# A change to a kernel

A Trainium2 kernel in raw Bass. Each change is traced through the code before it is run; then its result is given, and at the end why.

## The inputs

From the reference program:

~~~python
D_MODEL = 1024
BATCH = 1
SEQ = 1024
DEPTH = 1
CHUNK = 64
Q_BLOCK = 128
SB_HEAD_DIM = 64
SB_WIDTH = D_MODEL // 2
SB_HEADS = SB_WIDTH // SB_HEAD_DIM
GLA_HEADS = 4
GLA_K_WIDTH = D_MODEL // 4
GLA_V_WIDTH = D_MODEL // 2
GLA_KEY_DIM = GLA_K_WIDTH // GLA_HEADS
GLA_VAL_DIM = GLA_V_WIDTH // GLA_HEADS
GLA_RANK = 16
GLA_GATE_TEMP = 16.0
N_BRANCH = 2
EPS = 1e-6
IN_SPLITS = (SB_WIDTH, SB_WIDTH, SB_WIDTH, SB_WIDTH,
             GLA_K_WIDTH, GLA_K_WIDTH, GLA_V_WIDTH, GLA_V_WIDTH,
             GLA_RANK,
             D_MODEL, D_MODEL)
N_IN = 4 * SB_WIDTH + 2 * GLA_K_WIDTH + 2 * GLA_V_WIDTH + GLA_RANK + N_BRANCH * D_MODEL
kernel_name = "stickbreak_gla_gated_hybrid"
_drawn_inputs = setup_inputs
def setup_inputs(seed: int = 0) -> dict:
    key = jax.random.key(seed)
    ks = jax.random.split(key, 12)
    f32 = jnp.float32
    x = jax.random.normal(ks[0], (BATCH, SEQ, D_MODEL), f32)
    g_pre = 1.0 + 0.02 * jax.random.normal(ks[1], (DEPTH, D_MODEL), f32)
    w_in = jax.random.normal(ks[2], (DEPTH, D_MODEL, N_IN), f32) * D_MODEL ** -0.5
    b_gate = 0.01 * jax.random.normal(ks[3], (DEPTH, N_BRANCH * D_MODEL), f32)
    w_alpha_up = jax.random.normal(ks[4], (DEPTH, GLA_RANK, GLA_K_WIDTH), f32) * GLA_RANK ** -0.5
    b_alpha_up = 0.01 * jax.random.normal(ks[5], (DEPTH, GLA_K_WIDTH), f32)
    g_gla_norm = 1.0 + 0.02 * jax.random.normal(ks[6], (DEPTH, GLA_VAL_DIM), f32)
    w_o_sb = jax.random.normal(ks[7], (DEPTH, SB_WIDTH, D_MODEL), f32) * SB_WIDTH ** -0.5
    w_o_gla = jax.random.normal(ks[8], (DEPTH, GLA_V_WIDTH, D_MODEL), f32) * GLA_V_WIDTH ** -0.5
    w_out = jax.random.normal(ks[9], (DEPTH, D_MODEL, D_MODEL), f32) * D_MODEL ** -0.5
    g_final = 1.0 + 0.02 * jax.random.normal(ks[10], (D_MODEL,), f32)
    return {"x": x, "g_pre": g_pre, "w_in": w_in, "b_gate": b_gate,
            "w_alpha_up": w_alpha_up, "b_alpha_up": b_alpha_up, "g_gla_norm": g_gla_norm,
            "w_o_sb": w_o_sb, "w_o_gla": w_o_gla, "w_out": w_out, "g_final": g_final}
def setup_inputs(seed=0):
    import zlib
    import numpy as np
    out = dict(_drawn_inputs(seed))
    spreads = {}
    factors = {'g_pre': 3.721,
     'b_gate': 28.864,
     'b_alpha_up': 24.25,
     'g_gla_norm': 23.582,
     'g_final': 8.487}
    for name, (base, spread) in spreads.items():
        noise = np.random.default_rng([zlib.crc32(name.encode()), seed]).standard_normal(out[name].shape)
        drawn = base * np.exp(spread * noise) if base else spread * noise
        out[name] = __import__('jax').numpy.asarray(drawn.astype(out[name].dtype))
    for name, factor in factors.items():
        out[name] = (out[name] * factor).astype(out[name].dtype)
    return out
~~~

## The kernel

This version passes the check below. Parts that the changes do not touch are left out, as marked.

~~~python
from contextlib import ExitStack
import concourse.bass as bass
from concourse import mybir
ALU = mybir.AluOpType
ACT = mybir.ActivationFunctionType
F32 = mybir.dt.float32
F32R = mybir.dt.float32r
BF16 = mybir.dt.bfloat16
I32 = mybir.dt.int32
P = 128
HALF = 512
NEG = -1.0e30
EPS = 1e-6
D = 1024
SEQ = 1024
SBW = D // 2
HD = 64
GKW = D // 4
GVW = D // 2
DV = 128
CH = 64
RANK = 16
KT = D // P
ST = SEQ // P
# ... lines 25 to 38 left out
STACK_STEPS = (9, 14)
SECOND_STEPS = (1, 3)
# ... lines 41 to 43 left out
    steps, at = [], 0
# ... lines 45 to 50 left out
    for step in range(STEPS):
        if step in (1, 2):
# ... lines 53 to 92 left out
NP = 7
PROD_BANK = (0, 1, 2, 3, 0, 2, 3)
# ... lines 95 to 100 stand in the diff
    numbers, at = {}, 0
    for ev in gla_events():
# ... lines 103 to 105 left out
        elif ev[0] == "sc":
# ... lines 107 to 109 left out
TURN = turn_numbers()
ROUNDS = plan_rounds()
RPP = len(ROUNDS)
R0 = 2 * KT
LAST_ROUND = {r[2]: n for n, r in enumerate(ROUNDS) if r[0] == "w"}
def stickbreak_gla_hybrid(nc, x, g_pre, w_in, b_gate, w_alpha_up, b_alpha_up, g_gla_norm,
                          w_o_sb, w_o_gla, w_out, g_final, out):
    x_rows = x[0].rearrange("(t p) d -> t p d", p=P)
    out_rows = out[0].rearrange("(t p) d -> t p d", p=P)
# ... lines 119 to 121 left out
    w_out_v = w_out[0].rearrange("(k p) c -> p k c", p=P)
    with ExitStack() as ctx:
        base = (nc.sbuf_base + 63) // 64 * 64
        K = 1024
        def at(name, kb, shape, dt=F32):
            return nc.alloc_sbuf_tensor_at(name, shape, dt, offset=base + int(kb * K))
# ... lines 128 to 136 left out
        stats = at("stats", 25.75, [P, 64])
        w_up = at("w_up", 27, [P, GKW])
# ... lines 139 to 141 left out
        F = 124
# ... lines 143 to 186 left out
        mT = at("mT", F + 40, [P, KT, SEQ])
# ... lines 188 to 193 left out
        gw_hi = [at(f"gw_hi{j}", kb, [P, 4, P], F32R) for j, kb in enumerate(ITEM_AT)]
        gw_lo = [at(f"gw_lo{j}", kb + 2, [P, 4, P], F32R) for j, kb in enumerate(ITEM_AT)]
# ... lines 196 to 202 left out
        wout_raw = [at(f"wout_raw{c}", kb, [P, 2, HALF]) for c, kb in enumerate(WOUT_AT)]
        wout_hi = [at("wout_hi0", 92, [P, KT, HALF], F32R), at("wout_hi1", 108, [P, KT, HALF], F32R)]
# ... lines 205 to 217 stand in the diff
        tr = [bank("tr0"), bank("tr1")]
        sc = bank("sc", 2)
# ... lines 220 to 226 left out
        ring4 = [sc[:, 0:HALF], sc[:, HALF:2 * HALF], ob[0][:, :], ob[1][:, :]]
        gate_banks = [[pj[0][:, :], pj[1][:, :], tr[0][:, :], tr[1][:, :]], ring4]
        def sem(name):
            return ctx.enter_context(nc.semaphore(name))
# ... lines 231 to 240 left out
        x_normed = sem("x_normed")
# ... lines 242 to 246 left out
        proj_ready = sem("proj_ready")
# ... lines 248 to 256 left out
        tr_ready = sem("tr_ready")
# ... lines 258 to 263 left out
        up_loaded = sem("up_loaded")
# ... lines 265 to 284 left out
        m_ready = sem("m_ready")
# ... lines 286 to 293 left out
        prod_done = sem("prod_done")
        p1_copied = sem("p1_copied")
        comb = sem("comb")
        sig_a = sem("sig_a")
        sig_b = sem("sig_b")
        m_step = sem("m_step")
# ... lines 300 to 302 left out
        wout_loaded = [sem(f"wout_loaded{c}") for c in range(KT)]
        mt_hi = sem("mt_hi")
# ... lines 305 to 310 stand in the diff
        o5_ready = sem("o5_ready")
        o5_free = sem("o5_free")
        ss5 = sem("ss5")
        rstd5 = sem("rstd5")
        y_done = sem("y_done")
        tail_step = sem("tail_step")
        tail_out = sem("tail_out")
        stored = [sem("stored0"), sem("stored1")]
        block = ctx.enter_context(nc.Block())
        N4 = 28
        R3 = R0 + RPP * PAIRS
# ... lines 322 to 333 left out
        def _(sp):
            def load_x(tiles):
                for t in tiles:
                    sp.dma_start(x_t[:, t, :], x_rows[t]).then_inc(x_loaded[t], 16)
            def load(n, col, slot):
                if not isinstance(n, int):
                    col = sp.snap(col)
                if not isinstance(n, int) or n >= 2:
                    sp.wait_ge(lo_done, n - 1)
                sp.dma_start(w_raw[:, slot, :, :], w_in_v[:, :, bass.ds(col, P)])\
                    .then_inc(raw_loaded[slot], 16)
            load_x(range(4))
            load(0, COL_Q, 0)
            load(1, COL_K, 1)
# ... lines 348 to 355 stand in the diff
                for part in (k_hi, k_lo):
                    sp.dma_start(part[e][other, :].bitcast(F32), part[e][own, :].bitcast(F32)).then_inc(twin_done[e], 16)
            def feed(i, col_q, col_k):
                load(4 * i + 6, COL_V + P + P * i, 0)
                twin(1, 4 * i + 4)
                load(4 * i + 7, COL_Z + P + P * i, 1)
# ... lines 362 to 371 stand in the diff
            for n, col in GLA_COL.items():
                load(n, col, n % 2)
# ... lines 374 to 377 left out
            def load_y(n):
                sp.wait_ge(lo_done, n - 1)
                parts = ((0, 0), (0, 1)) if n == 30 else Y_PARTS[n]
                for side, loaded in enumerate((raw_loaded, half_loaded)):
                    u, br = parts[side]
# ... lines 383 to 400 left out
            for n in range(31, Y_LAST + 1):
                if n + 2 <= Y_LAST:
                    load_y(n + 2)
                if n == 36:
                    sp.wait_ge(t_lo, 12)
                    load_graw(0)
                store_y(n)
            sp.wait_ge(item_lo, NP)
            load_graw(1)
            for parity in range(2):
                sp.wait_ge(y_stored[parity], 16 * (Y_BANKS - 4) // 2)
# ... lines 412 to 418 stand in the diff
                sp.wait_ge(item_lo, NP * (v + 1))
                if v + 1 < NP:
# ... lines 421 to 424 left out
                sp.wait_ge(m_step, 3 * v)
                load_back(v)
# ... lines 427 to 453 stand in the diff
            pool.memset(ident_bf[:, :], 0.0).then_inc(const_done, 1)
            pool.memset(mask_neg[:, :], 0.0).then_inc(const_done, 1)
            pool.wait_ge(const_done, 3)
            pool.affine_select(out=ident_bf[:, :], in_=ident_bf[:, :], compare_op=ALU.not_equal, fill=1.0, base=0,
# ... lines 458 to 463 stand in the diff
            pool.memset(sT[:, :, :, :], 0.0).then_inc(const_done, 1)
            pool.wait_ge(const_done, 8)
            pool.affine_select(out=mask8[:, :, :], in_=mask8[:, :, :], compare_op=ALU.is_ge, fill=0.0, base=CH,
                               pattern=[[0, ST], [1, CH]], channel_multiplier=-1).then_inc(const_done, 1)
            pool.wait_ge(const_done, 9)
            pool.affine_select(out=mask8[0:CH, :, :], in_=mask8[0:CH, :, :], compare_op=ALU.is_ge, fill=0.0, base=0,
                               pattern=[[0, ST], [1, CH]], channel_multiplier=-1).then_inc(const_done, 1)
# ... lines 471 to 476 stand in the diff
            pe.wait_ge(vec_loaded, 64)
            pe.transpose(pj[0][:, 0:27], vec_rows[:, :], ident[0:27, 0:27]).then_inc(vec_turned, 1)
            def turn_first(t):
                pe.wait_ge(x_normed, t + 1)
                for k in range(KT - 1):
                    mm = pe.transpose(first7[k][:, P * t:P * t + P], x_t[:, t, P * k:P * k + P], ident[:, :])
                    if t == 3:
                        mm.then_inc(tr_ready, 1)
            def turn_x(rounds):
                for r in rounds:
                    g, k = r // KT, r % KT
                    pe.wait_ge(tr_free, turn_after(r))
                    for t in range(4):
                        if k == 0:
                            pe.wait_ge(x_normed, 4 * g + t + 1)
                        mm = pe.transpose(x_bank(r)[:, P * t:P * t + P],
# ... lines 493 to 749 left out
            def gate_block(v, j):
                bank_of = gate_banks[v % 2][PROD_BANK[j]]
# ... lines 752 to 761 left out
                if v >= 2 and j in (1, 2, 3):
                    pe.wait_ge(comb, 5 * (v - 2) + (1, 4, 5)[j - 1])
                if j == 4:
                    pe.wait_ge(p1_copied, v + 1)
                if j in (5, 6):
                    pe.wait_ge(comb, 5 * v + j - 3)
                pe.wait_ge(item_lo, NP * v + j + 1)
                for k in range(4):
                    for p in range(3):
                        mm = pe.matmul(bank_of, (gw_lo if p == 2 else gw_hi)[j][:, k, :], moving[j][p == 1][:, k, :],
                                       start=(j < 4 and k == 0 and p == 0), stop=(k == 3 and p == 2),
                                       skip_group_check=True)
                mm.then_inc(prod_done, 1)
# ... lines 775 to 801 stand in the diff
            act.sem_inc(gate_free, 2)
            load_small(act)
            act.wait_ge(const_done, 1)
            act.wait_ge(cols_ready, 1)
            act.activation(scratch[:, :], stats[:, 63:64], ACT.Sqrt)
            def row_norms(tiles):
                for t in tiles:
# ... lines 809 to 811 left out
                    act.activation(junk[:, :], x_t[:, t, :], ACT.Square, accum_out=stats[:, t:t + 1])\
                        .then_inc(sq_done, 1)
                    act.wait_ge(sq_done, 2 * t + 1)
                    act.activation(stats[:, 8 + t:9 + t], stats[:, t:t + 1], ACT.Sqrt,
                                   bias=stats[:, 63:64], scale=1.0 / D).then_inc(sq_done, 1)
            def h_high(rounds):
                for r in rounds:
                    g, k = r // KT, r % KT
                    act.wait_ge(tr_ready, r + 1)
                    act.activation(h_hi[:, k, HALF * g:HALF * g + HALF], x_bank(r)[:, :], ACT.Copy,
                                   scale=cols[:, k:k + 1]).then_inc(tr_act, 1)
# ... lines 823 to 836 left out
            def stage_whole(dst, c, h):
                act.wait_ge(proj_ready, c + 1)
                act.wait_ge(proj_free, c)
                lo, mid, hi = HALF * h, HALF * h + 256, HALF * h + HALF
# ... lines 841 to 849 left out
            h_high(range(4))
            high_part(1, 1, 1, None, None)
            h_high(range(4, KT))
            row_norms(range(4, 6))
            act.wait_ge(lr_loaded, 16)
            act.activation(w_lr[:, :, 0:RANK], lr_raw[:, :, :], ACT.Copy).then_inc(lr_split, 1)
            row_norms([6])
            act.wait_ge(raw2_loaded, 16)
            act.activation(w2_hi[:, :, :], w2_raw[:, :, :], ACT.Copy).then_inc(hi_done, 1)
            row_norms([7])
# ... lines 860 to 876 stand in the diff
                act.activation(scratch[:, :], stats[:, 63:64], ACT.Sigmoid)
                for step in range(STEPS):
                    if step < 16:
                        keys = (step % 8 + 1) * P
                        act.wait_ge(scores_ready, 16 * i + step + 1)
                        act.activation(surv[:, step % 2, 0:keys], sc[:, 0:keys], ACT.Sigmoid, scale=-HD ** -0.5)
                        act.activation(beta[:, step % 2, 0:keys], sc[:, 0:keys], ACT.Sigmoid, scale=HD ** -0.5)\
                            .then_inc(sig_done, 1)
                    for n, r in enumerate(ROUNDS):
                        if r[0] == "v" and r[1] == step:
                            act.wait_ge(tr_ready, RPP * i + R0 + n + 1)
# ... lines 888 to 892 left out
                    if step in STACK_STEPS and not last:
                        part = STACK_STEPS.index(step)
# ... lines 895 to 1080 left out
            for v in range(NP):
# ... lines 1082 to 1099 left out
                act.activation(gates2[:, 1, HALF:SEQ], gates2[:, 1, HALF:SEQ], ACT.Sigmoid,
                               bias=cols[:, 17 + v:18 + v]).then_inc(sig_b, 1)
                if v + 1 < NP:
                    high_item(v + 1, 3)
                act.wait_ge(prod_done, NP * v + 5)
                act.activation(gates2[:, 0, 0:HALF], gate_banks[v % 2][0], ACT.Sigmoid,
                               bias=cols[:, 9 + v:10 + v]).then_inc(sig_a, 1)
# ... lines 1107 to 1111 left out
                act.wait_ge(comb, 5 * v + 4)
                act.activation(gates2[:, 0, HALF:SEQ], gates2[:, 0, HALF:SEQ], ACT.Sigmoid,
# ... lines 1114 to 1151 stand in the diff
            dve.sem_inc(o_free, 2)
            dve.memset(stats[:, 63:64], EPS).then_inc(cols_ready, 1)
# ... lines 1154 to 1156 left out
            dve.tensor_tensor_scan(ramp[:, 1, :], ramp[:, 0, :], ramp[:, 0, :], 0.0, ALU.mult, ALU.add)\
# ... lines 1158 to 1177 left out
            def h_low(rounds):
                for r in rounds:
                    g, k = r // KT, r % KT
                    hs = slice(HALF * g, HALF * g + HALF)
                    dve.wait_ge(tr_act, r + 1)
                    dve.scalar_tensor_tensor(out=h_lo[:, k, hs], in0=x_bank(r)[:, :], scalar=cols[:, k:k + 1],
                                             in1=h_hi[:, k, hs].bitcast(F32), op0=ALU.mult, op1=ALU.subtract)\
                        .then_inc(tr_free, 1)
# ... lines 1186 to 1209 left out
            h_low(range(4, KT))
            norm_rows(range(4, 6))
            dve.wait_ge(lr_split, 1)
            dve.tensor_tensor(w_lr[:, :, RANK:2 * RANK], lr_raw[:, :, :], w_lr[:, :, 0:RANK].bitcast(F32),
                              ALU.subtract).then_inc(lr_split, 1)
            norm_rows([6])
            dve.wait_ge(hi_done, 3)
            dve.tensor_tensor(w2_lo[:, :, :], w2_raw[:, :, :], w2_hi[:, :, :].bitcast(F32),
                              ALU.subtract).then_inc(lo_done, 1)
            norm_rows([7])
# ... lines 1220 to 1235 stand in the diff
                for step in range(STEPS):
                    if step < 16:
# ... lines 1238 to 1240 left out
                        dve.tensor_tensor_scan(s[:, ::-1], s[:, ::-1], s[:, ::-1], 1.0, ALU.mult, ALU.bypass)\
                            .then_inc(scan_done, 1)
                        dve.wait_ge(scan_done, 16 * i + step + 1)
                        dve.tensor_tensor(beta[:, step % 2, 0:keys], beta[:, step % 2, 0:keys],
                                          surv[:, step % 2, 1:keys + 1], ALU.mult).then_inc(w_ready, 1)
                    for n, r in enumerate(ROUNDS):
# ... lines 1247 to 1252 left out
                    if step in SECOND_STEPS:
                        part = SECOND_STEPS.index(step)
                        stack(1, part, 4 * i + 2 + part)
                    if step in STACK_STEPS and not last:
                        part = STACK_STEPS.index(step)
# ... lines 1258 to 1520 left out
            for v in range(NP):
# ... lines 1522 to 1558 left out
                dve.wait_ge(prod_done, NP * v + 6)
                dve.tensor_tensor(s_a2, s_b1, banks[2], ALU.add).then_inc(comb, 1)
                if v + 1 == NP:
                    wout_low(4)
                dve.wait_ge(sig_a, 2 * v + 2)
                dve.wait_ge(back_loaded, 32 * v + 32)
                dve.tensor_tensor(mT[:, KT - 2 - v, :], s_a, y_back[:, 0, :], ALU.mult).then_inc(m_step, 1)
# ... lines 1566 to 1575 stand in the diff
                dve.tensor_tensor(s_b[:, hs], s_b[:, hs], y_back[:, 1, hs], ALU.mult).then_inc(m_step, 1)
                dve.wait_ge(m_step, 3 * NP - 2 + done)
                dve.tensor_tensor(mT[:, 0, hs], mT[:, 0, hs], s_b[:, hs], ALU.add).then_inc(m_step, 1)
# ... lines 1579 to 1620 stand in the diff
def kernel(**inputs):
    import numpy as np
# ... lines 1623 to 1626 left out
    for name in _INS:
        a = np.ascontiguousarray(inputs[name])
        arrays[f"in_{name}"] = a
        args.append(nc.dram_tensor(f"in_{name}", a.shape, mybir.dt.from_np(a.dtype), kind="ExternalInput").ap())
    args.append(nc.dram_tensor("out_y", (1, SEQ, D), F32, kind="ExternalOutput").ap())
# ... lines 1632 to 1634 left out
~~~

## The check

Each version is built for the chip and then run in the instruction-level simulator with its race detector on. The run must end, and the outputs must be finite and agree with the reference within bounds. A version can fail by a data race, a semaphore race, a deadlock, NaN or inf, wrong values, a read of memory that it has not written, or a refusal by the build. The simulator fills memory that was never written with NaN and refuses most reads of bytes that still belong to an earlier tile.

## Change 1, to the kernel above

~~~diff
--- before.py
+++ after.py
@@ -95,6 +95,7 @@
 Y_PARTS = {31: ((1, 0), (2, 0)), 32: ((3, 0), (4, 0)), 33: ((5, 0), (6, 0)), 34: ((7, 0), (7, 1)),
            35: ((1, 1), (2, 1)), 36: ((3, 1), (4, 1)), 37: ((5, 1), (6, 1))}
 Y_LAST = 37
+OP_STEPS = 9
 Y_SB_BANKS = 18
 Y_BANKS = 32
 def turn_numbers():
@@ -205,13 +206,26 @@
         wout_lo = [at("wout_lo0", 28, [P, KT, HALF], F32R), at("wout_lo1", 44, [P, KT, HALF], F32R)]
         m_hi = [at("m_hi0", F, [P, KT, P], F32R), at("m_hi1", F + 8, [P, KT, P], F32R)]
         m_lo = [at("m_lo0", F + 4, [P, KT, P], F32R), at("m_lo1", F + 12, [P, KT, P], F32R)]
-        x_res = at("x_res", F + 20, [P, 2, D])
-        y_row = at("y_row", F + 32, [P, 2, D])
-        y_out = at("y_out", 8, [P, 2, D])
+        TW_AT = ((92, 28), (60, 68), (76, 84), (F + 20, F + 32))
+        tw = [[at(f"tw{i}_{part}", kb, [P, 4, HALF], F32R) for part, kb in enumerate(pair)]
+              for i, pair in enumerate(TW_AT)]
+        OUT_AT = (F + 16, F + 28, 0, 4, F, F + 4, F + 8)
+        om_hi = [at(f"om_hi{o}", kb, [P, 4, P], F32R) for o, kb in enumerate(OUT_AT)]
+        om_lo = [at(f"om_lo{o}", kb + 2, [P, 4, P], F32R) for o, kb in enumerate(OUT_AT)]
+        os3 = at("os3", F + 80, [P, 4, P])
+        os2 = at("os2", F + 12, [P, 4, P])
+        o_sum = at("o_sum", F + 14, [P, HALF])
+        x_res = at("x_res", 8, [P, 4, D])
         g_fin = at("g_fin", F + 72, [P, D])
         junk5 = at("junk5", F + 76, [P, D])
         g_fin_row = at("g_fin_row", 4, [1, D])
         y_dram = nc.dram_tensor("y_scratch", (NP, 2, P, SEQ), F32, kind="Internal").ap()
+        w_dram = nc.dram_tensor("w_scratch", (2, 4, P, 4, HALF), F32, kind="Internal").ap()
+        wrow = [at("wrow0", 104, [P, 2, D]), at("wrow1", 112, [P, 2, D])]
+        wsum = [at(f"wsum{k}", kb, [P, 4, HALF]) for k, kb in enumerate((F + 52, F + 68.125, F + 16, F + 52))]
+        wsum_h = [at(f"wsum_h{k}", kb, [P, 4, HALF], F32R) for k, kb in enumerate((F + 8, F + 40, F + 8, 108))]
+        wsum_l = [at(f"wsum_l{k}", kb, [P, 4, HALF], F32R)
+                  for k, kb in enumerate((F + 52, F + 68.125, F + 16, 100))]
         def bank(name, n=1):
             return ctx.enter_context(nc.psum_tensor(name, [P, n * HALF], F32))
         pj = [bank("pj0"), bank("pj1")]
@@ -305,6 +319,18 @@
         mt_lo = sem("mt_lo")
         wout_h = sem("wout_h")
         wout_l = sem("wout_l")
+        wrow_loaded = [sem("wrow_loaded0"), sem("wrow_loaded1")]
+        wsum_done = sem("wsum_done")
+        wsum_hi = sem("wsum_hi")
+        wsum_lo = sem("wsum_lo")
+        wsum_stored = [sem(f"wsum_stored{n}") for n in range(5)]
+        tw_loaded = [sem(f"tw_loaded{n}") for n in range(4)]
+        os_ready = sem("os_ready")
+        om_high = sem("om_high")
+        om_low = sem("om_low")
+        out_prod = sem("out_prod")
+        pair_step = sem("pair_step")
+        u2_copied = sem("u2_copied")
         fin_loaded = sem("fin_loaded")
         fin_bc = sem("fin_bc")
         xr_loaded = [sem("xr_loaded0"), sem("xr_loaded1")]
@@ -348,8 +374,18 @@
             load_x(range(4, 8))
             sp.dma_start(w2_raw[:, :, :], w_in_v[:, :, COL_V:COL_V + P]).then_inc(raw2_loaded, 16)
             sp.dma_start(lr_raw[:, :, :], w_in_v[:, :, COL_LR:COL_LR + RANK]).then_inc(lr_loaded, 16)
-            for c in range(8):
-                sp.dma_start(w_up[RANK * c:RANK * (c + 1), :], w_alpha_up[0]).then_inc(up_loaded, 16)
+            def load_wrow(k):
+                if k >= 2:
+                    sp.wait_ge(wsum_done, 4 * (k - 2) + 4)
+                sp.dma_start(wrow[k % 2][:, :, :], w_out_v[:, k::4, :]).then_inc(wrow_loaded[k % 2], 16)
+            def store_wsum(part, k):
+                if part == 0:
+                    sp.wait_ge(wsum_hi, 2 * k + 2)
+                else:
+                    sp.wait_ge(wsum_lo, 2 * k + 2)
+                sp.dma_start(w_dram[part, :, :, k, :].rearrange("t p c -> p t c"),
+                             (wsum_l if part else wsum_h)[k][:, :, :].bitcast(F32))\
+                    .then_inc(wsum_stored[4 if k == 3 and part else k], 16)
             def twin(e, stacks):
                 own, other = slice(HD * e, HD * e + HD), slice(HD * (1 - e), HD * (1 - e) + HD)
                 sp.wait_ge(stack_ready, stacks)
@@ -362,10 +398,23 @@
                 load(4 * i + 8, col_q, 0)
                 twin(0, 4 * i + 6)
                 load(4 * i + 9, col_k, 1)
+            load_wrow(0)
+            load_wrow(1)
             load(3, COL_Z, 1)
             load(4, COL_Q + P, 0)
+            for c in range(8):
+                sp.dma_start(w_up[RANK * c:RANK * (c + 1), :], w_alpha_up[0]).then_inc(up_loaded, 16)
+            load_wrow(2)
+            load_wrow(3)
+            for k in range(3):
+                for part in range(2):
+                    store_wsum(part, k)
             twin(0, 2)
             load(5, COL_K + P, 1)
+            for part in range(2):
+                store_wsum(part, 3)
+            for n, stores in enumerate((32, 32, 32, 16, 16)):
+                sp.wait_ge(wsum_stored[n], stores)
             with sp.Fori(0, PAIRS - 2) as i:
                 feed(i, COL_Q + 2 * P + P * i, COL_K + 2 * P + P * i)
             feed(PAIRS - 2, COL_GQ, COL_GK)
@@ -412,7 +461,7 @@
             sp.wait_ge(y_ready, Y_BANKS)
             load_back(0)
             def load_wout(c):
-                e, kk = c // 4, 2 * (c % 4)
+                e, kk = 1 - c // 4, 2 * (c % 4)
                 sp.dma_start(wout_raw[c][:, :, :], w_out_v[:, kk:kk + 2, e * HALF:(e + 1) * HALF])\
                     .then_inc(wout_loaded[c], 16)
             for v in range(1, NP):
@@ -427,27 +476,45 @@
             sp.wait_ge(prod_done, NP * (NP - 1) + 3)
             for c in range(3, KT):
                 load_wout(c)
-            def store(t):
-                for e in range(2):
-                    es = slice(HALF * e, HALF * e + HALF)
-                    sp.wait_ge(y_done, 2 * t + e + 1)
-                    sp.dma_start(out_rows[t][:, es], y_out[:, t % 2, es]).then_inc(stored[t % 2], 16)
+            def load_tw(n):
+                for part in range(2):
+                    sp.dma_start(tw[n][part][:, :, :].bitcast(F32), w_dram[part, n]).then_inc(tw_loaded[n], 16)
+            def load_res(p):
+                for side in range(2):
+                    sp.dma_start(x_res[:, 2 * (p % 2) + side, :], x_rows[2 * p + side]).then_inc(xr_loaded[p % 2], 16)
+            def store(p, side, done):
+                sp.wait_ge(y_done, done)
+                sp.dma_start(out_rows[2 * p + side], x_res[:, 2 * (p % 2) + side, :]).then_inc(stored[p % 2], 16)
             sp.wait_ge(wout_l, 3)
             sp.dma_start(g_fin_row[0:1, :], g_final.rearrange("(a d) -> a d", a=1)).then_inc(fin_loaded, 16)
-            for t in range(ST):
-                if t >= 2:
-                    sp.wait_ge(o5_free, 2 * (t - 2) + 2)
-                else:
-                    sp.wait_ge(prod_done, NP * NP)
-                sp.dma_start(x_res[:, t % 2, :], x_rows[t]).then_inc(xr_loaded[t % 2], 16)
-                if t >= 1:
-                    store(t - 1)
+            sp.wait_ge(prod_done, NP * NP - 1)
+            load_tw(2)
+            sp.wait_ge(m_step, 3 * NP + 2)
+            load_res(0)
+            sp.wait_ge(prod_done, NP * NP)
+            load_tw(3)
+            sp.wait_ge(wout_l, KT)
+            load_tw(1)
+            sp.wait_ge(o5_ready, 2)
+            load_tw(0)
+            load_res(1)
+            store(0, 0, 1)
+            store(0, 1, 2)
+            sp.wait_ge(stored[0], 32)
+            load_res(2)
+            store(1, 1, 3)
+            store(1, 0, 4)
+            sp.wait_ge(stored[1], 32)
+            load_res(3)
+            store(2, 1, 5)
+            store(2, 0, 6)
+            store(3, 1, 7)
             sp.wait_ge(tail_out, 1)
-            sp.dma_start(out_rows[ST - 1][:, 0:HALF], y_out[:, 1, 0:HALF]).then_inc(stored[1], 16)
-            sp.wait_ge(y_done, 2 * ST - 1)
-            sp.dma_start(out_rows[ST - 1][:, HALF:D], y_out[:, 1, HALF:D]).then_inc(stored[1], 16)
-            for s in stored:
-                sp.wait_ge(s, 16 * ST)
+            sp.dma_start(out_rows[ST - 2][:, 0:HALF], x_res[:, 2, 0:HALF]).then_inc(stored[1], 16)
+            sp.wait_ge(y_done, ST)
+            sp.dma_start(out_rows[ST - 2][:, HALF:D], x_res[:, 2, HALF:D]).then_inc(stored[1], 16)
+            sp.wait_ge(stored[0], 64)
+            sp.wait_ge(stored[1], 80)
         @block.gpsimd
         def _(pool):
             pool.memset(surv[:, :, :], 1.0).then_inc(const_done, 1)
@@ -458,6 +525,21 @@
                                pattern=[[-1, P]], channel_multiplier=1).then_inc(const_done, 1)
             pool.affine_select(out=mask_neg[:, :], in_=mask_neg[:, :], compare_op=ALU.is_gt, fill=NEG,
                                base=0, pattern=[[-1, P]], channel_multiplier=1).then_inc(const_done, 1)
+            pool.wait_ge(x_normed, ST)
+            for k in range(4):
+                top, low = wrow[k % 2][:, 0, :], wrow[k % 2][:, 1, :]
+                ts = wsum[k]
+                pool.wait_ge(wrow_loaded[k % 2], 16 * (k // 2) + 16)
+                if k == 2:
+                    pool.wait_ge(tr_ready, R0)
+                if k == 3:
+                    pool.wait_ge(wsum_stored[0], 32)
+                pool.tensor_tensor(ts[:, 0, :], top[:, HALF:D], top[:, 0:HALF], ALU.subtract).then_inc(wsum_done, 1)
+                pool.tensor_tensor(ts[:, 2, :], low[:, HALF:D], top[:, HALF:D], ALU.subtract).then_inc(wsum_done, 1)
+                pool.wait_ge(wsum_done, 4 * k + 1)
+                pool.tensor_tensor(ts[:, 1, :], low[:, HALF:D], ts[:, 0, :], ALU.subtract).then_inc(wsum_done, 1)
+                pool.wait_ge(wsum_done, 4 * k + 3)
+                pool.tensor_tensor(ts[:, 3, :], low[:, 0:HALF], ts[:, 1, :], ALU.subtract).then_inc(wsum_done, 1)
             pool.wait_ge(g_done, 8 * PAIRS)
             pool.memset(mask8[:, :, :], 1.0).then_inc(const_done, 1)
             pool.memset(reset[:, :], 1.0).then_inc(const_done, 1)
@@ -471,6 +553,23 @@
             pool.memset(reset[:, 0:SEQ:CH], 0.0).then_inc(const_done, 1)
             pool.wait_ge(fin_loaded, 16)
             pool.partition_broadcast(g_fin[:, :], g_fin_row[0:1, :], P).then_inc(fin_bc, 1)
+            pool.wait_ge(m_ready, 2)
+            pool.wait_ge(m_step, 3 * NP + 2)
+            for p in range(1, 4):
+                a, b = slice(2 * P * p, 2 * P * p + P), slice(2 * P * p + P, 2 * P * p + 2 * P)
+                o11, o21, o12, o22 = mT[:, 4:KT, a], mT[:, 4:KT, b], mT[:, 0:4, a], mT[:, 0:4, b]
+                if p > 1:
+                    pool.wait_ge(om_low, NP * (p - 2) + 6)
+                pool.tensor_tensor(os3[:, :, :], o11, o21, ALU.subtract).then_inc(os_ready, 1)
+                pool.wait_ge(os_ready, 4 * (p - 1) + 1)
+                pool.tensor_tensor(o21, o21, o22, ALU.add).then_inc(os_ready, 1)
+                pool.wait_ge(os_ready, 4 * (p - 1) + 2)
+                if p == 1:
+                    pool.wait_ge(o5_ready, 4)
+                pool.tensor_tensor(os2[:, :, :], o21, o11, ALU.subtract).then_inc(os_ready, 1)
+                pool.wait_ge(os_ready, 4 * (p - 1) + 3)
+                pool.wait_ge(om_low, NP * (p - 1) + 1)
+                pool.tensor_tensor(o12, o12, os2[:, :, :], ALU.subtract).then_inc(os_ready, 1)
         @block.tensor
         def _(pe):
             pe.wait_ge(ident_ready, 5)
@@ -775,27 +874,56 @@
             for v in range(NP):
                 for j in range(NP):
                     gate_block(v, j)
-            for t in range(ST):
-                for e in range(2):
-                    c = 2 * t + e
-                    if c >= 4:
-                        pe.wait_ge(o5_free, c - 3)
-                    elif c == 0:
-                        pe.wait_ge(comb, 5 * (NP - 1))
-                        pe.wait_ge(sig_a, 2 * (NP - 1))
-                    for u in range(KT):
-                        k = KT - 1 - u
-                        if t == 0 and u % 2 == 0:
-                            pe.wait_ge(wout_l, 4 * e + u // 2 + 1)
-                        if c == 0 and k in (0, KT - 1):
-                            pe.wait_ge(mt_lo, 1 if k else 2)
-                        if t and e == 0 and u == 0:
-                            pe.wait_ge(mt_lo, t + 2)
-                        for p in range(3):
-                            mm = pe.matmul(ring4[c % 4], (m_lo if p == 2 else m_hi)[t % 2][:, k, :],
-                                           (wout_lo if p == 1 else wout_hi)[e][:, u, :],
-                                           start=(u == 0 and p == 0), stop=(u == KT - 1 and p == 2))
-                    mm.then_inc(o5_ready, 1)
+            for c in range(4):
+                t, e, part = c % 2, 1 - c // 2, c // 2
+                if c == 0:
+                    pe.wait_ge(comb, 5 * (NP - 1))
+                    pe.wait_ge(sig_a, 2 * (NP - 1))
+                if c == 1:
+                    pe.wait_ge(mt_lo, 3)
+                for u in range(KT):
+                    k = KT - 1 - u
+                    if t == 0 and u % 2 == 0:
+                        pe.wait_ge(wout_l, 4 * part + u // 2 + 1)
+                    if c == 0 and k in (0, KT - 1):
+                        pe.wait_ge(mt_lo, 1 if k else 2)
+                    for p in range(3):
+                        mm = pe.matmul(ring4[c], (m_lo if p == 2 else m_hi)[t][:, k, :],
+                                       (wout_lo if p == 1 else wout_hi)[part][:, u, :],
+                                       start=(u == 0 and p == 0), stop=(u == KT - 1 and p == 2))
+                mm.then_inc(o5_ready, 1)
+            w11 = (wout_hi[1][:, 0:4, :], wout_lo[1][:, 0:4, :])
+            w21 = (wout_hi[1][:, 4:KT, :], wout_lo[1][:, 4:KT, :])
+            w22 = (wout_hi[0][:, 4:KT, :], wout_lo[0][:, 4:KT, :])
+            wt1, wt2, wt3, wt4 = [(hi[:, :, :], lo[:, :, :]) for hi, lo in tw]
+            out_moving = [w21, wt4, w11, wt1, wt2, wt3, w22]
+            OUT_BANK = (0, 3, 1, 2, 1, 3, 2)
+            READ_BY = {4: 3, 5: 2, 6: 4}
+            TW_OF = {1: 3, 3: 0, 4: 1, 5: 2}
+            def out_block(p, o):
+                done = OP_STEPS * (p - 1)
+                if o == 0 and p == 1:
+                    pe.wait_ge(comb, 5 * NP)
+                    pe.wait_ge(sig_a, 2 * NP)
+                if o == 0 and p == 2:
+                    pe.wait_ge(o5_free, 4)
+                if o == 0 and p == 3:
+                    pe.wait_ge(pair_step, OP_STEPS)
+                if o in READ_BY:
+                    pe.wait_ge(pair_step, done + READ_BY[o])
+                if p == 1 and o in TW_OF:
+                    pe.wait_ge(tw_loaded[TW_OF[o]], 32)
+                pe.wait_ge(om_low, NP * (p - 1) + o + 1)
+                bank_of = gate_banks[(p + 1) % 2][OUT_BANK[o]]
+                for j in range(4):
+                    for q in range(3):
+                        mm = pe.matmul(bank_of, (om_lo if q == 2 else om_hi)[o][:, 3 - j, :],
+                                       out_moving[o][q == 1][:, j, :], start=(o < 4 and j == 0 and q == 0),
+                                       stop=(j == 3 and q == 2), skip_group_check=True)
+                mm.then_inc(out_prod, 1)
+            for p in range(1, 4):
+                for o in range(NP):
+                    out_block(p, o)
         @block.scalar
         def _(act):
             act.sem_inc(sig_done, 1)
@@ -860,17 +988,37 @@
             stage(stage_q, 0, 0, 0)
             stage(stage_k, 1, 0, 1)
             h_high(range(KT, KT + 3))
+            def wsum_high(k, half):
+                hs = slice(2 * half, 2 * half + 2)
+                act.wait_ge(wsum_done, 4 * k + 4)
+                if k == 2:
+                    act.wait_ge(wsum_stored[0], 32)
+                act.activation(wsum_h[k][:, hs, :], wsum[k][:, hs, :], ACT.Copy).then_inc(wsum_hi, 1)
             lr_quarters(0)
-            h_high(range(KT + 3, R0))
+            h_high([KT + 3])
+            wsum_high(0, 0)
+            h_high([KT + 4])
+            wsum_high(0, 1)
+            h_high(range(KT + 5, R0))
             stage(v_t, 2, 0, 0)
+            for half in range(2):
+                wsum_high(1, half)
             stage(stage_q, 3, 1, 1)
+            for half in range(2):
+                wsum_high(2, half)
             stage(stage_k, 4, 1, 0)
             act.wait_ge(proj_free, 5)
+            act.wait_ge(wsum_stored[1], 32)
             for part in range(2):
                 stack(0, part)
             high_part(3, 1, 2, proj_ready, 5)
+            wsum_high(3, 0)
             stage(v_t, 5, 1, 1)
+            wsum_high(3, 1)
             lr_quarters(1)
+            act.wait_ge(wsum_lo, 8)
+            act.wait_ge(wsum_stored[2], 32)
+            act.wait_ge(wsum_stored[3], 16)
             def pair(i, last):
                 plan = plan_projection()
                 dsts = [None, stage_q, stage_k, v_t]
@@ -1114,38 +1262,83 @@
                                bias=cols[:, 9 + v:10 + v]).then_inc(sig_a, 1)
                 if v + 1 < NP:
                     high_item(v + 1, 5)
-            def split_m(t):
-                if t >= 2:
-                    act.wait_ge(o5_ready, 2 * (t - 2) + 2)
-                else:
-                    act.wait_ge(wout_l, 4)
-                act.activation(m_hi[t % 2][:, :, :], mT[:, :, P * t:P * t + P], ACT.Copy).then_inc(mt_hi, 1)
             finish_b(NP - 1)
             split_m0(1)
+            act.wait_ge(prod_done, NP * (NP - 1) + 4)
+            act.wait_ge(wout_l, 4)
+            act.activation(m_hi[1][:, :, :], mT[:, :, P:2 * P], ACT.Copy).then_inc(mt_hi, 1)
             wout_high(6)
             wout_high(7)
-            for t in range(ST - 1):
-                split_m(t + 1)
-                act.wait_ge(o5_free, 2 * t + 2)
-                act.activation(junk5[:, :], y_row[:, t % 2, :], ACT.Square, accum_out=stats[:, 48 + t % 2:49 + t % 2])\
+            def out_source(p, o):
+                a, b = slice(2 * P * p, 2 * P * p + P), slice(2 * P * p + P, 2 * P * p + 2 * P)
+                return (mT[:, 0:4, a], mT[:, 0:4, b], mT[:, 4:KT, a], mT[:, 4:KT, b], os2[:, :, :], os3[:, :, :],
+                        mT[:, 0:4, a])[o]
+            def high_out(p, o):
+                if p == 1:
+                    if o < 3:
+                        act.wait_ge(prod_done, NP * NP)
+                        act.wait_ge(m_step, 3 * NP + 2)
+                    if o == 3:
+                        act.wait_ge(fin_bc, 1)
+                    if o >= 4:
+                        act.wait_ge(o5_ready, 4 if o == 6 else 3)
+                else:
+                    act.wait_ge(out_prod, NP * (p - 2) + o + 1)
+                if o >= 3:
+                    act.wait_ge(os_ready, 4 * (p - 1) + (2, 3, 1, 4)[o - 3])
+                act.activation(om_hi[o][:, :, :], out_source(p, o), ACT.Copy).then_inc(om_high, 1)
+            def square(n, row):
+                act.activation(junk5[:, :], x_res[:, row, :], ACT.Square, accum_out=stats[:, 48 + n % 2:49 + n % 2])\
                     .then_inc(ss5, 1)
-                act.wait_ge(ss5, 2 * t + 1)
-                act.activation(stats[:, 50 + t % 2:51 + t % 2], stats[:, 48 + t % 2:49 + t % 2], ACT.Sqrt,
+                act.wait_ge(ss5, 2 * n + 1)
+                act.activation(stats[:, 50 + n % 2:51 + n % 2], stats[:, 48 + n % 2:49 + n % 2], ACT.Sqrt,
                                bias=stats[:, 63:64], scale=1.0 / D).then_inc(ss5, 1)
-            done = 2 * ST - 2
-            act.wait_ge(o5_free, 2 * ST - 1)
-            act.activation(junk5[:, 0:HALF], y_row[:, 1, 0:HALF], ACT.Square, accum_out=stats[:, 54:55])\
+            def copy_u2(p):
+                act.wait_ge(out_prod, NP * (p - 1) + 5)
+                act.wait_ge(pair_step, OP_STEPS * (p - 1))
+                act.activation(o_sum[:, :], gate_banks[(p + 1) % 2][1], ACT.Copy).then_inc(u2_copied, 1)
+            for o in range(4):
+                high_out(1, o)
+            act.wait_ge(o5_free, 3)
+            square(0, 0)
+            high_out(1, 5)
+            act.wait_ge(o5_free, 4)
+            square(1, 1)
+            high_out(1, 4)
+            high_out(1, 6)
+            for p in range(1, 3):
+                row, done = 2 * (p % 2), OP_STEPS * (p - 1)
+                for o in range(4):
+                    high_out(p + 1, o)
+                copy_u2(p)
+                for o in range(4, NP - 1):
+                    high_out(p + 1, o)
+                act.wait_ge(pair_step, done + 8)
+                square(2 * p, row + 1)
+                high_out(p + 1, NP - 1)
+                act.wait_ge(pair_step, done + 9)
+                square(2 * p + 1, row)
+            done, ss = 2 * OP_STEPS, 12
+            act.wait_ge(pair_step, done + 3)
+            act.activation(junk5[:, 0:HALF], x_res[:, 2, 0:HALF], ACT.Square, accum_out=stats[:, 54:55])\
                 .then_inc(ss5, 1)
-            act.wait_ge(o5_free, 2 * ST)
-            act.activation(junk5[:, HALF:D], y_row[:, 1, HALF:D], ACT.Square, accum_out=stats[:, 55:56])\
+            copy_u2(3)
+            act.wait_ge(pair_step, done + 8)
+            act.wait_ge(ss5, ss + 1)
+            act.activation(junk5[:, :], x_res[:, 3, :], ACT.Square, accum_out=stats[:, 48:49]).then_inc(ss5, 1)
+            act.wait_ge(ss5, ss + 2)
+            act.activation(stats[:, 50:51], stats[:, 48:49], ACT.Sqrt, bias=stats[:, 63:64], scale=1.0 / D)\
+                .then_inc(ss5, 1)
+            act.wait_ge(pair_step, done + 9)
+            act.activation(junk5[:, HALF:D], x_res[:, 2, HALF:D], ACT.Square, accum_out=stats[:, 55:56])\
                 .then_inc(ss5, 1)
             act.wait_ge(tail_step, 1)
-            act.wait_ge(ss5, done + 2)
+            act.wait_ge(ss5, ss + 4)
             act.activation(stats[:, 51:52], stats[:, 55:56], ACT.Sqrt, bias=stats[:, 56:57], scale=1.0 / D)\
                 .then_inc(ss5, 1)
             act.wait_ge(rstd5, ST)
             act.wait_ge(tail_step, 2)
-            act.activation(y_out[:, 1, 0:HALF], y_out[:, 1, 0:HALF], ACT.Copy, scale=stats[:, 53:54])\
+            act.activation(x_res[:, 2, 0:HALF], x_res[:, 2, 0:HALF], ACT.Copy, scale=stats[:, 53:54])\
                 .then_inc(tail_out, 1)
         @block.vector
         def _(dve):
@@ -1220,16 +1413,35 @@
             stage(stage_q, 0, 0, 0)
             stage(stage_k, 1, 0, 1)
             h_low(range(KT, KT + 3))
+            def wsum_low(k, half):
+                hs = slice(2 * half, 2 * half + 2)
+                dve.wait_ge(wsum_hi, 2 * k + half + 1)
+                dve.tensor_tensor(wsum_l[k][:, hs, :], wsum[k][:, hs, :], wsum_h[k][:, hs, :].bitcast(F32),
+                                  ALU.subtract).then_inc(wsum_lo, 1)
             lr_quarters(0)
-            h_low(range(KT + 3, R0))
+            h_low(range(KT + 3, KT + 5))
+            wsum_low(0, 0)
+            h_low([KT + 5])
+            wsum_low(0, 1)
+            h_low(range(KT + 6, R0))
             stage(v_t, 2, 0, 0)
+            for half in range(2):
+                wsum_low(1, half)
             stage(stage_q, 3, 1, 1)
+            for half in range(2):
+                wsum_low(2, half)
             stage(stage_k, 4, 1, 0)
+            dve.wait_ge(wsum_stored[1], 32)
             for part in range(2):
                 stack(0, part, part)
             low_part(3, 1)
             stage(v_t, 5, 1, 1)
+            dve.wait_ge(proj_ready, 6)
+            for half in range(2):
+                wsum_low(3, half)
             lr_quarters(1)
+            dve.wait_ge(wsum_stored[2], 32)
+            dve.wait_ge(wsum_stored[3], 16)
             dve.wait_ge(const_done, 1)
             def pair(i, last):
                 plan = plan_projection()
@@ -1566,10 +1778,6 @@
                 if v + 1 < NP:
                     low_item(v + 1, 5)
                 last_block(v)
-            def split_m(t):
-                dve.wait_ge(mt_hi, t + 2)
-                dve.tensor_tensor(m_lo[t % 2][:, :, :], mT[:, :, P * t:P * t + P], m_hi[t % 2][:, :, :].bitcast(F32),
-                                  ALU.subtract).then_inc(mt_lo, 1)
             def merge_last(h, done):
                 hs = slice(HALF * h, HALF * h + HALF)
                 dve.wait_ge(sig_b, 2 * NP - h)
@@ -1579,42 +1787,98 @@
             merge_last(1, 1)
             merge_last(0, 3)
             split_m0(1)
+            def row_sum(c):
+                t, e = c % 2, 1 - c // 2
+                es = slice(HALF * e, HALF * e + HALF)
+                dve.wait_ge(o5_ready, c + 1)
+                dve.tensor_tensor(x_res[:, t, es], ring4[c], x_res[:, t, es], ALU.add).then_inc(o5_free, 1)
+            def out_source(p, o):
+                a, b = slice(2 * P * p, 2 * P * p + P), slice(2 * P * p + P, 2 * P * p + 2 * P)
+                return (mT[:, 0:4, a], mT[:, 0:4, b], mT[:, 4:KT, a], mT[:, 4:KT, b], os2[:, :, :], os3[:, :, :],
+                        mT[:, 0:4, a])[o]
+            def low_out(p, o, nth):
+                dve.wait_ge(om_high, NP * (p - 1) + nth + 1)
+                dve.tensor_tensor(om_lo[o][:, :, :], out_source(p, o), om_hi[o][:, :, :].bitcast(F32), ALU.subtract)\
+                    .then_inc(om_low, 1)
+            def norm_row(n, row):
+                dve.wait_ge(ss5, 2 * n + 2)
+                if n >= 2:
+                    dve.wait_ge(y_done, n - 1)
+                dve.reciprocal(stats[:, 52 + n % 2:53 + n % 2], stats[:, 50 + n % 2:51 + n % 2]).then_inc(rstd5, 1)
+                dve.wait_ge(rstd5, n + 1)
+                dve.scalar_tensor_tensor(out=x_res[:, row, :], in0=x_res[:, row, :],
+                                         scalar=stats[:, 52 + n % 2:53 + n % 2], in1=g_fin[:, :],
+                                         op0=ALU.mult, op1=ALU.mult).then_inc(y_done, 1)
+            dve.wait_ge(mt_hi, 3)
+            dve.tensor_tensor(m_lo[1][:, :, :], mT[:, :, P:2 * P], m_hi[1][:, :, :].bitcast(F32), ALU.subtract)\
+                .then_inc(mt_lo, 1)
             for c in range(5, KT):
                 wout_low(c)
+            dve.wait_ge(xr_loaded[0], 32)
+            row_sum(0)
+            for o in range(2):
+                low_out(1, o, o)
+            row_sum(1)
+            for o in range(2, 4):
+                low_out(1, o, o)
+            row_sum(2)
+            row_sum(3)
+            low_out(1, 4, 5)
+            low_out(1, 5, 4)
+            low_out(1, 6, 6)
             dve.wait_ge(fin_bc, 1)
-            done = 2 * ST - 2
-            def row_sum(t, e):
-                c, es = 2 * t + e, slice(HALF * e, HALF * e + HALF)
-                dve.wait_ge(o5_ready, c + 1)
-                dve.tensor_tensor(y_row[:, t % 2, es], ring4[c % 4], x_res[:, t % 2, es], ALU.add).then_inc(o5_free, 1)
-            for t in range(ST - 1):
-                split_m(t + 1)
-                dve.wait_ge(xr_loaded[t % 2], 16 * (t // 2 + 1))
-                for e in range(2):
-                    row_sum(t, e)
-                dve.wait_ge(ss5, 2 * t + 2)
-                dve.reciprocal(stats[:, 52 + t % 2:53 + t % 2], stats[:, 50 + t % 2:51 + t % 2]).then_inc(rstd5, 1)
-                dve.wait_ge(rstd5, t + 1)
-                if t >= 2:
-                    dve.wait_ge(stored[t % 2], 32 * (t // 2))
-                for e in range(2):
-                    es = slice(HALF * e, HALF * e + HALF)
-                    dve.scalar_tensor_tensor(out=y_out[:, t % 2, es], in0=y_row[:, t % 2, es],
-                                             scalar=stats[:, 52 + t % 2:53 + t % 2], in1=g_fin[:, es],
-                                             op0=ALU.mult, op1=ALU.mult).then_inc(y_done, 1)
-            dve.wait_ge(xr_loaded[1], 16 * ST // 2)
-            row_sum(ST - 1, 0)
-            dve.wait_ge(ss5, done + 1)
-            dve.tensor_scalar(stats[:, 56:57], stats[:, 54:55], 1.0 / D, EPS, ALU.mult, ALU.add).then_inc(tail_step, 1)
-            dve.wait_ge(stored[1], 32 * (ST // 2 - 1))
-            dve.wait_ge(o5_free, 2 * ST - 1)
-            dve.tensor_tensor(y_out[:, 1, 0:HALF], y_row[:, 1, 0:HALF], g_fin[:, 0:HALF], ALU.mult)\
-                .then_inc(tail_step, 1)
-            row_sum(ST - 1, 1)
-            dve.wait_ge(ss5, done + 3)
+            norm_row(0, 0)
+            norm_row(1, 1)
+            for p in range(1, 4):
+                row, done = 2 * (p % 2), OP_STEPS * (p - 1)
+                banks = gate_banks[(p + 1) % 2]
+                lo, hi = slice(0, HALF), slice(HALF, D)
+                xa1, xa2, xb1, xb2 = (x_res[:, row, lo], x_res[:, row, hi], x_res[:, row + 1, lo], x_res[:, row + 1, hi])
+                def gather(prods, step, out, in0, in1, op, after):
+                    dve.wait_ge(out_prod, NP * (p - 1) + prods)
+                    if after:
+                        dve.wait_ge(pair_step, done + after)
+                    dve.tensor_tensor(out, in0, in1, op).then_inc(pair_step, 1)
+                def next_low(o):
+                    if p < 3:
+                        low_out(p + 1, o, o)
+                if p > 1:
+                    norm_row(2 * p - 2, 2 * ((p - 1) % 2) + 1)
+                    norm_row(2 * p - 1, 2 * ((p - 1) % 2))
+                dve.wait_ge(xr_loaded[p % 2], 32 * (p // 2 + 1))
+                gather(1, 1, xa1, banks[0], xa1, ALU.add, 0)
+                gather(2, 2, xb2, xb2, banks[3], ALU.subtract, 0)
+                next_low(0)
+                next_low(1)
+                gather(3, 3, xa1, banks[1], xa1, ALU.add, 1)
+                next_low(2)
+                gather(4, 4, xb2, banks[2], xb2, ALU.add, 2)
+                if p == 3:
+                    dve.wait_ge(ss5, 13)
+                    dve.tensor_scalar(stats[:, 56:57], stats[:, 54:55], 1.0 / D, EPS, ALU.mult, ALU.add)\
+                        .then_inc(tail_step, 1)
+                    dve.tensor_tensor(xa1, xa1, g_fin[:, 0:HALF], ALU.mult).then_inc(tail_step, 1)
+                next_low(3)
+                dve.wait_ge(u2_copied, p)
+                gather(5, 5, xa2, o_sum[:, :], xa2, ALU.add, 0)
+                next_low(4)
+                gather(6, 6, o_sum[:, :], o_sum[:, :], banks[3], ALU.add, 5)
+                gather(6, 7, xb1, xb1, o_sum[:, :], ALU.add, 6)
+                gather(6, 8, xb2, xb2, o_sum[:, :], ALU.add, 6)
+                next_low(5)
+                gather(7, 9, xa2, banks[2], xa2, ALU.add, 5)
+                next_low(6)
+            dve.wait_ge(ss5, 15)
+            dve.wait_ge(y_done, 5)
+            dve.reciprocal(stats[:, 52:53], stats[:, 50:51]).then_inc(rstd5, 1)
+            dve.wait_ge(rstd5, ST - 1)
+            dve.scalar_tensor_tensor(out=x_res[:, 3, :], in0=x_res[:, 3, :], scalar=stats[:, 52:53], in1=g_fin[:, :],
+                                     op0=ALU.mult, op1=ALU.mult).then_inc(y_done, 1)
+            dve.wait_ge(ss5, 17)
+            dve.wait_ge(y_done, 6)
             dve.reciprocal(stats[:, 53:54], stats[:, 51:52]).then_inc(rstd5, 1)
             dve.wait_ge(rstd5, ST)
-            dve.scalar_tensor_tensor(out=y_out[:, 1, HALF:D], in0=y_row[:, 1, HALF:D], scalar=stats[:, 53:54],
+            dve.scalar_tensor_tensor(out=x_res[:, 2, HALF:D], in0=x_res[:, 2, HALF:D], scalar=stats[:, 53:54],
                                      in1=g_fin[:, HALF:D], op0=ALU.mult, op1=ALU.mult).then_inc(y_done, 1)
 _INS = ["x", "g_pre", "w_in", "b_gate", "w_alpha_up", "b_alpha_up", "g_gla_norm",
         "w_o_sb", "w_o_gla", "w_out", "g_final"]
~~~

### Trace

1. Inventory, in diff order.
   - `OP_STEPS = 9`.
   - New buffers `tw`, `om_hi/lo`, `os2/os3`, `o_sum`, a four-row `x_res`, `wrow`, `wsum*`, and DRAM `w_dram`.
   - Twenty new semaphores.
   - SP: `load_wrow`, `store_wsum`, moved `w_up` loads, `e = 1 - c // 4`, and a new tail.
   - Pool: weight sums and operand sums.
   - PE: four row blocks on `ring4`, then `out_block` on alternating `gate_banks`.
   - ACT and DVE: `wsum_high/low`, `high_out/low_out`, `copy_u2`, `gather`, norms and a last-row tail.

2. Is the seven-product algebra right? The weight tiles are ts0=W12−W11=T1, ts2=W22−W12=T3, ts1=W22−T1=T2 and ts3=W21−T2=−T4. The operands are os3=A11−A21, o21 becomes S1=A21+A22, os2=S1−A11, and o12 becomes A12−S2. `out_moving` pairs A12·W21, A22·(−T4), A11·W11, S1·T1, S2·T2, S3·T3 and S4·W22. Banks end as b1=P1+P6 and b3=P7−P4, and b2 holds P5, then P5+P3. Row by row:
   - xa1 = P2+P1.
   - xb2 = −(−P4)+P5+(U2+P7−P4) = U2+P7+P5.
   - xb1 = U2+P7−P4.
   - xa2 = U2+P5+P3.

   All four quadrants are right.

3. Do tiles pair correctly? mT slot 7−u goes with weight tile u. A11 is `mT[:, 4:KT]`, and `3 - j` gives slot 7−j for tile j. `w_out_v[:, k::4, :]` brings tiles k and k+4. The store puts four T kinds at `[part, t, :, k, :]`, and `w_dram[part, n]` reads [P,4,512] back. `wout[0]` now holds the right columns. c=0,1 use part 0 with e=1, and w22 comes from `wout_hi[0][:, 4:KT]`. These agree.

4. Accumulation: `start=(o < 4 ...)` clears banks 0,3,1,2, each once. o=4,5,6 add where the bits are set, which is the documented behaviour of a matmul without the first flag in the Trainium skill's PSUM page. They wait for `pair_step` 3, 2 and 4, exactly the gathers that read banks 1, 3 and 2.

5. Bank reuse: p=1 on gate_banks[0] waits `comb` 35 and `sig_a` 14. p=2 on ring4 waits `o5_free` 4. p=3 waits `pair_step` 9, and gather 5 had waited for `u2_copied`, so the ACT read of bank 1 is inside that chain.

6. Early weight sums. `wrow[0]` is reloaded after `wsum_done` 4, `wrow[1]` after 8. wsum[3] sits on wsum[0] (176 KiB), and Pool waits `wsum_stored[0]` 32. wsum_h[2] sits on wsum_h[0], and ACT waits the same 32. wsum_h[3] (108–116) and wsum_l[3] (100–108) cover wrow, and `wsum_done` 16 precedes both. In-place lows follow `wsum_hi` 2k+half+1. Stores total 32,32,32,16,16, which is what SP waits for before any pair.

7. Does this prefix deadlock? SP needs `wsum_done` 4 and 8 before the first stores. Pool reaches 8 without any store, and 12 needs `tr_ready` R0, which comes from rounds finished before. ACT's `wsum_high(2)` needs stores of k=0, which need `wsum_hi` 2 and `wsum_lo` 2, both earlier in ACT and DVE order. `stack` needs stored[1], whose producers also come earlier. SP's k=3 stores follow `load(5)`, needing `low_part(3)`, and DVE's `wsum_low(3)` then needs only `proj_ready` 6. No cycle.

8. Late addresses. om4, om5 and om6 cover m_hi0, m_lo0 and m_hi1: ACT waits `o5_ready` 3, 3 and 4. os2 covers m_lo1, and Pool waits `o5_ready` 4. o_sum at 138 is written after `out_prod` 5. om3 covers `g_fin_row`: `fin_bc` is awaited. tw0 covers the first halves of wout_hi0 and wout_lo0: `o5_ready` 2 covers c=0,1. What stood at 0–4, 8–24, 60–92 and 204–206 is in omitted lines (`ITEM_AT`, `WOUT_AT`, lines 128 to 186 and 196 to 202). The printed guards there are `prod_done` 48/49, `m_step` 23 and `wout_l` 8.

9. Is `m_step` 3·NP+2 = 23 the final count? Eighteen from v<6, one from s_a, two per `merge_last`: 18+1+4=23. It is the last merge.

10. Operand order p=1: ACT makes 0,1,2,3,5,4,6. `low_out(1, 4, 5)` waits `om_high` 6 and `low_out(1, 5, 4)` has that already. `om_low` rises in o order, matching PE. o12 is overwritten after `om_low` 7(p−1)+1, so A12 has been read. For p=2, Pool waits `om_low` 6, after lows 4 and 5. For p=3 it waits 13, the same point.

11. Circular waits in p=1's loop. Lows 0,1 of pair 2 need `out_prod` 1,2. High(2,3) needs os_ready 6, and Pool is released by `om_low` 6. `copy_u2(1)` needs product 5, which needs gather 3, which of pair 2's highs needs only 0,1. ACT then waits `pair_step` 8, needing product 6 and lows 3,4, all issued. High(2,6) needs Pool's fourth op and `om_low` 8, done. Pair 3: highs 3+ need Pool at `om_low` 13, given by `next_low(5)` in p=1. No cycle.

12. Rows and norms: square(2,3), square(3,2), square(4,1), square(5,0) match norm_row(2,3),(3,2),(4,1),(5,0) and stores with y_done 3,4,5,6. `xr_loaded` targets are 32 (p=1), 64 (p=2), 64 (p=3). Reuse of stats 50/51 is ordered because `pair_step` waits follow the reciprocals on DVE. `y_done` n−1 guards stats 52/53.

13. Tail: ss5 is 12 after six squares, 13 for the left half, 14/15 for row 3, 16 for the right half, 17 for the Sqrt. xa1·g_fin runs after ss5 13, itself behind `pair_step` 21, so gather 3 has landed although gather 4 waited only for step 2. rstd5 ends 7 then 8. stored[0]=64; stored[1]=32+16+32=80.

14. Moved split of m_hi[1]/m_lo[1]: mt_hi 3 and mt_lo 3 still match PE's c==1 wait. ACT gains `prod_done` 46. m_lo[1] now precedes wout_low(5), after all merges. Which items lay at 136–140 is not printed.

15. Legality: the new Pool operations use SBUF only, PSUM is read with one tensor input each, and f32r tiles filled by DMA use the bitcast that `twin` uses. The highest new end is 206 KiB plus base, and the value of `base` is not printed.

16. No fault follows from the printed lines. The riskiest new access is the o12 overwrite and the in-place x_res rows, closed by `om_low` NP*(p−1)+1 and by `stored`/`xr_loaded`. The residual risk is hidden placement under tw2 and x_res. The forecast is that the version passes.

Verdict before the run: it passes the check (chance of passing: 80 in 100).

### Result

The version passed the check. It also gave the right result on a Trainium2 chip.

## Why change 1 passed

A near version failed with a data race:

~~~text
PsumBankConflict: PSUM bank conflict (core 0): Activation READ(pj1) and the earlier DVE READ(pj1) both use PSUM bank 1, partitions 0-31, and nothing orders them: the earlier instruction is DVE instruction #761 and engine Activation is only synchronized with DVE instructions through #757.
Prior Instruction I-7432 : DVE TensorTensor wait:S[out_prod]>=5 out=[dt.float32@x_res_182_set+2560:[[4096, 128], [1, 512]]] in=[dt.float32@pj1_set:[[512, 128], [1, 512]], dt.float32@x_res_182_set+2560:[[4096, 128], [1, 512]]] op=AluOpType.add  update:S[pair_step]++1
[cut]
~~~

From that version to this one:

~~~diff
--- before.py
+++ after.py
@@ -1860,10 +1860,8 @@
                     dve.tensor_tensor(xa1, xa1, g_fin[:, 0:HALF], ALU.mult).then_inc(tail_step, 1)
                 next_low(3)
-                gather(5, 5, xa2, banks[1], xa2, ALU.add, 0)
+                dve.wait_ge(u2_copied, p)
+                gather(5, 5, xa2, o_sum[:, :], xa2, ALU.add, 0)
                 next_low(4)
-                if p > 1:
-                    dve.wait_ge(pair_step, done)
-                dve.wait_ge(u2_copied, p)
-                gather(6, 6, o_sum[:, :], o_sum[:, :], banks[3], ALU.add, 0)
+                gather(6, 6, o_sum[:, :], o_sum[:, :], banks[3], ALU.add, 5)
                 gather(6, 7, xb1, xb1, o_sum[:, :], ALU.add, 6)
                 gather(6, 8, xb2, xb2, o_sum[:, :], ALU.add, 6)
~~~

The tightest spot is `U2`, which both DVE and ACT need after the fifth product. `gate_banks[0][1]` is `pj1`. ACT's `copy_u2` waits for product 5 and copies that bank to `o_sum`. Here DVE runs `dve.wait_ge(u2_copied, p)` and then `gather(5, 5, xa2, o_sum[:, :], xa2, ALU.add, 0)`, so ACT is the only reader of the finished `U2` bank. DVE's earlier read, gather 3, is ordered too: product 5 waits for `pair_step` at `done + READ_BY[4]`, and `copy_u2` waits for that product.

The near version ran `gather(5, 5, xa2, banks[1], xa2, ALU.add, 0)` and waited for `u2_copied` only afterwards. Both engines were released by product 5 alone. The message names that DVE instruction, #761 (I-7432): `out_prod>=5` with output offset 2560, which is row 2 plus 512, so p = 1. Its partner is an Activation read of `pj1`, likely `copy_u2(1)`.

The rule is that two engines may not touch one bank in the same 32-partition quadrant unordered, even to read. It comes from the message and from the Trainium skill's "PSUM — Partial Sum Buffer", which measured ScalarE read with VectorE read colliding on trn2. The near version on a chip: not run.

Since gather 5 now reads `o_sum`, the in-place gather 6 waits for step 5.

The trace in hindsight. The forecast was right. Steps 4 and 5 hold the deciding facts: `READ_BY` puts gather 3 before product 5, and gather 5 waits for `u2_copied`. Step 5 used the latter only for PE's reuse of the bank. No step asked whether DVE and ACT could read bank 1 together, and step 16 named the `o12` overwrite and the `x_res` rows as riskiest instead.

Step 7 is false: "DVE's `wsum_low(3)` then needs only `proj_ready` 6". It also waits for `wsum_hi` 7 and 8, hence `wsum_done` 16. No cycle follows, since the k=0 stores that Pool needs come earlier.

Steps 8 and 14 left placements open in omitted lines, and step 15 left the value of `base` open; the pass settles these for the simulator and the correct chip run supports it.

To carry over. When a change lets two engines consume one PSUM result, check that a wait orders their reads of that bank as well as the next write. A wait on the matmul alone releases both readers together.
